# A change to a kernel

A Trainium2 kernel in raw Bass. Each change is traced through the code before it is run; then its result is given, and at the end why.

## The inputs

From the reference program:

~~~python
D_MODEL = 1024
BATCH = 1
SEQ = 256
DEPTH = 1
N_HEADS = 8
HEAD_DIM = 64
ATTN_WIDTH = N_HEADS * HEAD_DIM
MOBA_BLOCK = 256
MOBA_TOPK = 3
MOBA_Q_CHUNK = 64
POOL_WINDOWS = (2, 4, 8, 16)
POOL_GROUPS = len(POOL_WINDOWS)
POOL_WIDTH = D_MODEL // 2
POOL_GROUP_WIDTH = POOL_WIDTH // POOL_GROUPS
N_BRANCHES = 2
IN_WIDTH = 3 * ATTN_WIDTH + POOL_WIDTH + N_BRANCHES * D_MODEL
REL_BUCKETS = 32
REL_MAX_DIST = 128
N_EXPERT_GROUPS = 4
EXPERTS_PER_GROUP = 8
N_EXPERTS = N_EXPERT_GROUPS * EXPERTS_PER_GROUP
EXPERT_TOPK = 2
D_EXPERT = D_MODEL // 2
N_MOD = 6
EPS = 1e-6
NEG_INF = -1e30
DEPTH_2 = 2
HGRN_WIDTH = D_MODEL // 4
HGRN_HEADS = HGRN_WIDTH // HEAD_DIM
HGRN_CHUNK = 64
FOURIER_WIDTH = D_MODEL // 4
FOURIER_GROUPS = FOURIER_WIDTH // HEAD_DIM
ATTN_WIDTH_2 = D_MODEL // 2
ATTN_HEADS = ATTN_WIDTH_2 // HEAD_DIM
MIX_WIDTH = HGRN_WIDTH + FOURIER_WIDTH + ATTN_WIDTH_2
DILATED_PATTERNS = ((128, 1), (512, 4), (2048, 16))
ROPE_THETA = 10000.0
D_FF = 4 * D_MODEL
def setup_inputs(seed=0):
    out = dict(first_inputs(seed))
    for name, value in second_inputs(seed + 1).items():
        if name != "x":
            out[name + "_2"] = value
    return out
def setup_inputs(seed=0):
    import zlib
    import numpy as np
    out = dict(_drawn_inputs(seed))
    spreads = {}
    factors = {'norm1_g': 3.507,
     'b_gate': 8.0,
     'rel_bias': 2.692,
     'b_router_group': 8.0,
     'b_router_expert': 6.841,
     'attn_norm_w_2': 3.903,
     'hgrn_lower_bounds_2': 4.699,
     'final_norm_w_2': 2.698}
    for name, (base, spread) in spreads.items():
        noise = np.random.default_rng([zlib.crc32(name.encode()), seed]).standard_normal(out[name].shape)
        drawn = base * np.exp(spread * noise) if base else spread * noise
        out[name] = jnp.asarray(drawn.astype(out[name].dtype))
    for name, factor in factors.items():
        out[name] = (out[name] * factor).astype(out[name].dtype)
    return out
~~~

## The kernel

This version passes the check below. Parts that the changes do not touch are left out, as marked.

~~~python
import concourse.bass as bass
import concourse.mybir as mybir
import numpy as np
from concourse.alu_op_type import AluOpType as ALU
F32 = mybir.dt.float32
I32 = mybir.dt.int32
ACT = mybir.ActivationFunctionType
AX = mybir.AxisListType
P = 128
D = 1024
S = 256
KC = D // P
ST = S // P
HEADS, DH = 8, 64
EPS = 1e-6
NEG = -1e30
WINDOWS = (2, 4, 8, 16)
BUCKETS = 32
GROUPS, PER_GROUP = 4, 8
NE = GROUPS * PER_GROUP
SLOTS = 64
CAP = SLOTS
DE = 512
EC = DE // P
DEPTH2 = 2
LEVELS = (64, 32, 16, 8, 4, 2, 1)
NL = len(LEVELS) + 1
DFF = 4096
TILE = 2048
R = 12
T_ADA, T_IN, T_BRANCH, T_OUT = 24, 16, 4, 4
T_EXPERT = 6
T_LAYER = 12 + 4 + 16 + 16
N_TILES = T_ADA + T_IN + T_BRANCH + T_OUT + NE * T_EXPERT + DEPTH2 * T_LAYER
PRM = {}
_o = 0
for _n, _w in (("b_ada", 48), ("g1", 8), ("b_gate", 16), ("pool_scale", 4), ("g2", 8), ("gf", 8),
               ("c", 8), ("gf2", 8), ("layer", DEPTH2 * 16), ("lb_raw", DEPTH2 * 4), ("b_router", 36),
               ("w_router", 8 * 36), ("pool_w", 4 * 128)):
    PRM[_n] = (_o, _o + _w)
    _o += _w
N_PRM = _o
CST = {}
_o = 0
for _n, _w in (("ident", P), ("ones", P), ("headones", P), ("perm", P), ("invf", 1),
               ("first4", 4), ("first32", NE), ("lnmask", ST * S), ("dft_c", 2 * P),
               ("dft_t", 2 * ST * S), ("pool_a", 4 * ST * S), ("hmask", 2 * NL * P)):
    CST[_n] = (_o, _o + _w)
    _o += _w
N_CST = _o
NB_ROW = 3 * P
def constants():
    c = np.zeros((P, N_CST), np.float32)
    pos, row = np.arange(S), np.arange(P)
    def put(name, a):
        lo, hi = CST[name]
        c[:, lo:hi] = np.asarray(a, np.float64).reshape(P, hi - lo).astype(np.float32)
    put("ident", np.eye(P))
    put("ones", np.ones((P, P)))
    put("headones", (row[:, None] // DH == row[None] // DH))
    perm = np.zeros((P, P))
    for m in row:
        if m % DH < DH // 2:
            perm[m + DH // 2, m] = -1.0
        else:
            perm[m - DH // 2, m] = 1.0
    put("perm", perm)
    inv = np.float32(10000.0) ** (-np.arange(0, DH, 2, dtype=np.float32) / np.float32(DH))
    put("invf", inv[row % (DH // 2)])
    put("first4", np.broadcast_to(GROUPS - np.arange(GROUPS), (P, GROUPS)))
    put("first32", np.broadcast_to(NE - np.arange(NE), (P, NE)))
    dist = np.abs(pos[:, None] - pos[None])
    count = (dist <= 64) * 1 + (dist % 4 == 0) * 1 + (dist % 16 == 0) * 1
    ln = np.where(count > 0, np.log(np.maximum(count, 1)), NEG)
    put("lnmask", ln.reshape(ST, P, S).transpose(1, 0, 2))
    k = np.arange(DH)
    ang = 2 * np.pi * ((k[:, None] * k[None]) % DH) / DH
    blk = np.kron(np.eye(2), np.cos(ang)), np.kron(np.eye(2), np.sin(ang))
    put("dft_c", np.stack(blk, 1) / np.sqrt(DH))
    ang = 2 * np.pi * ((pos[:, None] * pos[None]) % S) / S
    dt = np.stack([np.cos(ang), -np.sin(ang)]) / np.sqrt(S)
    put("dft_t", dt.reshape(2, ST, P, S).transpose(2, 0, 1, 3))
    m = np.zeros((P, 2, NL, P))
    for n, h in enumerate(LEVELS):
        same = row[:, None] // (2 * h) == row[None] // (2 * h)
        left, right = row // h % 2 == 0, row // h % 2 == 1
        m[:, 0, n] = same & left[:, None] & right[None]
        m[:, 1, n] = same & right[:, None] & left[None]
    m[:, :, NL - 1] = np.eye(P)[:, None]
    put("hmask", m)
    a = np.zeros((4, S, S))
    for g, w in enumerate(WINDOWS):
        for t in pos:
            lo = max(t + 1 - w, 0)
            a[g, lo:t + 1, t] = 1.0 / (t + 1 - lo)
            a[g, t, t] -= 1.0
    put("pool_a", a.reshape(4, ST, P, S).transpose(2, 0, 1, 3))
    return c
def slot_constants():
    row = np.arange(P)
    tri = (row[:, None] < row[None]).astype(np.float32)
    slots = np.arange(SLOTS, dtype=np.float32)
    return np.concatenate([tri, np.broadcast_to(slots, (P, SLOTS))], 1)
def bias_table():
    m = np.arange(NB_ROW)
    n = np.maximum(m - (P - 1), 0)
    nf = np.maximum(n, 1).astype(np.float32)
    big = 16 + (np.log(nf / np.float32(16)) / np.float32(np.log(8.0)) * np.float32(16)).astype(np.int32)
    b = np.where(n < 16, n, np.minimum(big, BUCKETS - 1))
    t = np.zeros((BUCKETS + 1, NB_ROW), np.float32)
    past = m >= P - 1
    t[b[past], m[past]] = 1.0
    t[BUCKETS, ~past] = NEG
    return t
T_EXP = T_ADA + T_IN + T_BRANCH + T_OUT
T_LAYERS = T_EXP + NE * T_EXPERT
PAIRS = NE // 2
SEMS = ("x_in prm_in cst_in tab_in pos_in row_out bias_in mask_in slots_in result_out slots_freed "
        "cact_ready ada_acc ada_summed squares recip root h_scaled h_shifted trig_ready rope_ready lb_diff lb_exp lb_step "
        "dve_step route_exp_in route_exp_out picked most_known zero_ready x_moe "
        "row_max row_exp prob mixed1 "
        "mix_half o_half col_a col_b pick_ready pickw_ready gathered x_act x_dve gy_act gy_dve "
        "silu_done act_ready act_turned a_copied put_turned put_ready scattered "
        "over_ready over_filled over_diag over_cb over_cbs over_gate over_up over_silu over_mul over_a over_done over_h "
        "sig_ready forget log_in log_f keys cum_ready "
        "ex_in ex_out decay tmp_masked at_ready o_square o_scaled hg_ready rot_a rot_ready hid_relu hid_ready").split()
class Count:
    def __init__(self, sem):
        self.sem, self.n = sem, 0
    def up(self, ins):
        ins.then_inc(self.sem, 1)
        self.n += 1
        return ins
class Use:
    def __init__(self, n, use, ap):
        self.n, self.use, self.ap = n, use, ap
class G:
    def __init__(self, nc, ctx, dram, out):
        self.nc, self.dram, self.out = nc, dram, out
        sem = lambda n: ctx.enter_context(nc.semaphore(n))
        self.s = {n: sem(n) for n in SEMS}
        self.slot_filled = [sem(f"slot_filled_{i}") for i in range(R)]
        self.bank_full = [sem(f"bank_full_{i}") for i in range(8)]
        self.bank_free = [sem(f"bank_free_{i}") for i in range(8)]
        self.step = Count(self.s["dve_step"])
        self.at = {}
        self.fills = [0] * 8
        self.turn = 0
        self.owed = 0
        fix = lambda n, cols, dt=F32: ctx.enter_context(nc.sbuf_tensor(n, [P, cols], dt))
        self.ring = [fix(f"ring{i}", TILE) for i in range(R)]
        self.x_t, self.h_t = fix("x", KC * S), fix("h", KC * S)
        self.x, self.h = (t[:, :].rearrange("p (k t) -> p k t", k=KC) for t in (self.x_t, self.h_t))
        self.prm = fix("prm", N_PRM)
        self.cst = fix("cst", CST["pool_a"][0])
# ... lines 156 to 163 left out
        self.bank = [ctx.enter_context(nc.psum_tensor(f"bank{i}", [P, 512], F32)) for i in range(8)]
    def area(self, name, cols, dt=F32):
        off = (self.top + 31) // 32 * 32
        t = self.nc.alloc_sbuf_tensor_at(name, [P, cols], dt, offset=off)
        self.top = off + cols * 4
        assert self.top <= self.nc.sbuf_usable_end, (name, self.top)
        return t
    def chunks(self, name, n):
        return self.area(name, n * S)[:, :].rearrange("p (c t) -> p c t", c=n)
    def p(self, name, a=0, n=None):
        lo, hi = PRM[name]
        return self.prm[:, lo + a:(lo + a + n) if n is not None else hi]
    def c(self, name, a=0, n=None):
        lo, hi = CST[name]
        if name == "hmask":
            return self.pool_a[:, a:a + n]
        return self.cst[:, lo + a:(lo + a + n) if n is not None else hi]
    def take(self, e, key, n=None):
        if n is None:
            n = self.turn % 8
            self.turn += 1
        u = self.at[key] = Use(n, self.fills[n], self.bank[n][:, :])
        self.idle(e, n)
        self.fills[n] += 1
        return u
    def idle(self, e, n):
        if self.fills[n]:
            e.wait_ge(self.bank_free[n], self.fills[n])
    def full(self, e, *key):
        u = self.at[key]
        e.wait_ge(self.bank_full[u.n], u.use + 1)
        return u.ap
    def read(self, key, ins):
        return ins.then_inc(self.bank_free[self.at[key].n], 1)
    def evac(self, e, *key):
        u = self.at[key]
        e.wait_ge(self.bank_free[u.n], u.use + 1)
    def last(self, u, ins):
        return ins.then_inc(self.bank_full[u.n], 1)
    def filled(self, e, t):
        e.wait_ge(self.slot_filled[t % R], 16 * (t // R + 1))
        return self.ring[t % R]
    def hand_back(self, ins):
        if self.owed:
            ins.then_inc(self.s["slots_freed"], 1)
            self.owed -= 1
        return ins
    def after(self, e):
        if self.step.n:
            e.wait_ge(self.step.sem, self.step.n)
class Attn:
    def __init__(self, name, number, q, k, v, add, causal, out, pbuf, ptbuf, qk_ready, v_ready, first_score):
        self.name, self.base, self.q, self.k, self.v = name, 16 * number, q, k, v
        self.add, self.causal, self.out, self.pbuf, self.ptbuf = add, causal, out, pbuf, ptbuf
        self.qk_ready, self.v_ready, self.first_score = qk_ready, v_ready, first_score
    def keys(self, qt):
        return (qt + 1) * P if self.causal else S
    def pieces(self):
        return [(kt, qt) for kt in range(ST) for qt in range(ST) if not (self.causal and kt > qt)]
def memory(g):
    g.top = g.base
    g.bias = g.area("bias", HEADS * 384)
    q = g.area("q1", 4 * S)
    k_off = g.top
    k, u = (g.area(n, 4 * S) for n in ("k1", "u1"))
    v_off = g.top
    v = g.area("v1", 4 * S)
    g.q3, g.k3 = (t[:, :].rearrange("p (c t) -> p c t", c=4) for t in (q, k))
    g.v3, g.u3 = (t[:, :].rearrange("p (s f) -> p s f", s=ST) for t in (v, u))
    g.gate = g.area("gate", 16 * S)
    g.gate3 = g.gate[:, :].rearrange("p (c t) -> p c t", c=16)
    g.att = g.chunks("att1", 4)
    g.pol = g.q3
    g.pbuf = [g.area(f"p1_{i}", S)[:, :] for i in range(8)]
    g.ptbuf = [g.area(f"pt1_{i}", 2 * S)[:, :] for i in range(4)]
    g.rs, g.scr = g.area("rs1", S)[:, :], g.area("scr1", S)[:, :]
    mod_off = g.top
    g.mod, g.mod1 = g.area("mod", 48), g.area("mod1", 48)
    g.cact, g.sc1, g.sc2 = (g.area(n, KC) for n in ("cact", "sc1", "sc2"))
    g.rb = g.area("rb", 8)
    g.acc = [g.area(f"ada_acc{n}", 256) for n in range(2)]
    g.tab, g.row, g.tab_neg = (g.gate[:, 2048 + n * NB_ROW:2048 + (n + 1) * NB_ROW] for n in range(3))
    g.sq = g.gate[:, 0:KC * S].rearrange("p (k t) -> p k t", k=KC)
    g.top = k_off
    W = NE + 2
    g.z = g.area("z", ST * 36)[:, :].rearrange("p (s f) -> p s f", s=ST)
    g.rt = {n: g.area("rt_" + n, ST * NE) for n in ("comb", "sel", "one", "tmp", "p1", "p2", "picked", "over")}
    g.rt_g, g.rt_goh = g.area("rt_g", ST * GROUPS), g.area("rt_goh", ST * GROUPS)
    g.rt_m = g.area("rt_m", 16 * ST)
    rank, comb2 = g.area("rank", ST * W), g.area("comb2", ST * W)
    g.rank, g.comb = (a[:, :].rearrange("p (s e) -> p s e", s=ST) for a in (rank, comb2))
    g.rank_all, g.comb_all = rank, comb2
    g.over = g.rt["over"][:, :].rearrange("p (s e) -> p s e", s=ST)
    g.cnt_f = g.area("cnt_f", 1)
    g.slot_cst = g.area("slot_cst", P + SLOTS)
    g.zero = g.area("zero", 512)
    assert g.top <= v_off
    g.top = g.base
    g.x_s, g.a_s, g.act = g.area("x_s", KC * 2 * SLOTS), g.area("a_s", EC * 2 * SLOTS), g.area("act", DE)
    g.gy = [g.area(f"gy{n}", D) for n in range(2)]
    assert g.top <= k_off
    g.top = v_off
    g.pick, g.pickw = (g.area(n, ST * 2 * SLOTS) for n in ("pick", "pickw"))
    g.put = [g.area(f"put{n}", S) for n in range(2)]
    assert g.top <= mod_off
    g.h_tok = g.h_t[:, :].rearrange("p (s d) -> p s d", s=ST)
    g.iota = g.slot_cst[:, P:P + SLOTS]
    g.over_act = g.gate[:, 0:1024].rearrange("p (c t) -> p c t", c=EC)
    g.over_dg = g.gate[:, 3072:3072 + 2 * P]
    g.over_cbs = g.gate[:, 3328:3328 + S]
    g.top = g.base
    g.sq2 = g.chunks("sq2", 8)
    g.rs2, g.scr2 = g.area("rs2", S)[:, :], g.area("scr2", S)[:, :]
    hid_off = g.top + 256
    g.aq, g.sg, g.kk, g.cum, g.gs = (g.chunks(n, w) for n, w in (("aq", 2), ("sg", 4), ("kk", 4), ("cum", 4), ("gs", 2)))
# ... lines 279 to 289 left out
def first_attention(g):
    def add(hd, qt):
        o = hd * P if qt == 0 else HEADS * P + hd * S
        return g.bias[:, o:o + (qt + 1) * P][:, ::-1]
    def qk_ready(e, c):
        g.evac(e, "qk", c)
        g.evac(e, "qk", 4 + c)
    def v_ready(e):
        g.evac(e, "vu", 1, 1)
    def first_score(e):
        e.wait_ge(g.s["bias_in"], 32)
        e.wait_ge(g.s["rope_ready"], 2)
    return Attn("a", 0, g.q3, g.k3, g.v3, add, True, g.att, g.pbuf, g.ptbuf, qk_ready, v_ready, first_score)
def layer_attention(g, l):
    def qk_ready(e, c):
        e.wait_ge(g.s["rot_ready"], 4 * l + 3 + c // 2)
    def v_ready(e):
        g.evac(e, "av", l, 2, 1)
    def first_score(e):
        e.wait_ge(g.s["mask_in"], 16)
        g.full(e, "o", l, 1)
    pbuf = [g.m_all[:, i * S:(i + 1) * S] for i in range(8)]
    ptbuf = [g.m_all[:, (8 + 2 * i) * S:(10 + 2 * i) * S] for i in range(4)]
    return Attn("b%d" % l, 1 + l, g.cq, g.ck, g.cv, lambda hd, qt: g.c("lnmask", qt * S, S), False, g.mix[:, 4:8, :],
                pbuf, ptbuf, qk_ready, v_ready, first_score)
def ada_tile(n):
    return n if n < 8 else 8 + 2 * (n - 8)
def in_tile(j):
    return 9 + 2 * j
def layer_tile(l, j):
    return T_LAYERS + l * T_LAYER + j
def slot_free(sp, g, t):
    old = t - R
    if old < 0:
        return
    if T_EXP <= old < T_LAYERS:
        n = old - T_EXP
        sp.wait_ge(g.s["col_b" if n % 2 else "col_a"], n // 2 + 1)
    else:
        sp.wait_ge(g.s["slots_freed"], old + 1 if old < T_EXP else old + 1 - (T_LAYERS - T_EXP))
# ... lines 330 to 349 left out
def pe_norm(e, g, n, sq):
    u = g.take(e, ("ss", n))
    for k in range(KC):
        e.wait_ge(g.s["squares"], KC * n + k + 1)
        ins = e.matmul(u.ap[:, 0:S], g.c("ones"), sq[:, k, :], start=k == 0, stop=k == KC - 1)
        if k < KC - 1:
            g.hand_back(ins)
    g.last(u, ins)
def h_ready(e, g, n, k):
    e.wait_ge(g.s["h_shifted" if n < 2 else "h_scaled"], KC * n + k + 1)
def pe_chunk(e, g, key, w, j, width, kc, acts, ready):
    u = g.take(e, key)
    for k in range(kc):
        ready(k)
        ins = e.matmul(u.ap[:, 0:S], w[:, k * width + j * P:k * width + (j + 1) * P], acts[:, k, :], start=k == 0, stop=k == kc - 1)
        if k < kc - 1:
            g.hand_back(ins)
    g.last(u, ins)
def pe_tokens(e, g, key, w, acts, ready):
    for tt in range(ST):
        u = g.take(e, (*key, tt))
        for k in range(KC):
            ready(k)
            ins = e.matmul(u.ap[:, 0:256], acts[:, k, tt * P:(tt + 1) * P], w[:, k * 256:(k + 1) * 256], start=k == 0, stop=k == KC - 1)
            if k < KC - 1:
                g.hand_back(ins)
        g.last(u, ins)
def pe_scores(e, g, A, c):
    for j in range(2):
        for qt in range(ST):
            lo, nk = DH * j, A.keys(qt)
            u = g.take(e, (A.name, "s", c, j, qt))
            A.qk_ready(e, c)
            g.last(u, e.matmul(u.ap[:, 0:nk], A.q[lo:lo + DH, c, qt * P:(qt + 1) * P], A.k[lo:lo + DH, c, 0:nk], start=True, stop=True))
def pe_turn(e, g, A, c):
    for j in range(2):
        u = g.take(e, (A.name, "t", c, j))
        e.wait_ge(g.s["prob"], A.base + 4 * c + 2 * j + 2)
        for n, (kt, qt) in enumerate(A.pieces()):
            pr = A.pbuf[(4 * c + 2 * j + qt) % 8]
            ins = e.transpose(u.ap[:, n * P:(n + 1) * P], pr[:, kt * P:(kt + 1) * P], g.c("ident"))
        g.last(u, ins)
def pe_mix(e, g, A, c):
    u = g.take(e, (A.name, "m", c))
    A.v_ready(e)
    w = P if A.causal else S
    for j in range(2):
        pt, hd, lo = A.ptbuf[(2 * c + j) % 4], 2 * c + j, DH * j
        g.evac(e, A.name, "t", c, j)
        e.matmul(u.ap[lo:lo + DH, 0:S], A.v[:, 0, hd * DH:(hd + 1) * DH], pt[:, 0:S], start=True, stop=False)
        ins = e.matmul(u.ap[lo:lo + DH, S - w:S], A.v[:, 1, hd * DH:(hd + 1) * DH], pt[:, S:S + w], start=False, stop=True)
        if j == 0:
            ins.then_inc(g.s["mix_half"], 1)
    g.last(u, ins)
def pe_attention_step(e, g, A, c):
    if c < 4:
        pe_scores(e, g, A, c)
    if 1 <= c <= 4:
        pe_turn(e, g, A, c - 1)
    if 2 <= c <= 5:
        pe_mix(e, g, A, c - 2)
def pe_ada(e, g, n, ap):
    e.wait_ge(g.s["ada_acc"], n + 1)
    g.hand_back(e.matmul(ap[:, 0:1], g.acc[n % 2][:, 0:P], g.c("ones", 0, 1), start=True, stop=True))
    ins = e.matmul(ap[:, 1:2], g.acc[n % 2][:, P:2 * P], g.c("ones", 0, 1), start=True, stop=True)
    g.owed += 1
    return ins
def pe_ada_step(e, g, n):
    u = g.take(e, ("ada", n))
    g.last(u, pe_ada(e, g, n, u.ap[:, 0:2]))
def pe_first(e, g, A):
    for n in ("x_in", "prm_in", "cst_in"):
        e.wait_ge(g.s[n], 16)
    u = g.take(e, ("row",))
    e.wait_ge(g.s["tab_in"], 48)
    g.last(u, e.matmul(u.ap[0:HEADS, 0:NB_ROW], g.rb[0:BUCKETS, 0:HEADS], g.tab[0:BUCKETS, :], start=True, stop=True))
    pe_norm(e, g, 0, g.sq)
    u = g.take(e, ("mod0",))
    for n in range(8):
        ins = pe_ada(e, g, n, u.ap[:, 2 * n:2 * n + 2])
        if n < 7:
            ins.then_inc(g.s["ada_summed"], 1)
    g.last(u, ins)
    ready = lambda k: h_ready(e, g, 0, k)
    for j in range(4):
        w = g.filled(e, in_tile(j))
        for jj in range(2):
            pe_chunk(e, g, ("qk", 2 * j + jj), w, jj, 256, KC, g.h, ready)
        g.owed += 1
        pe_ada_step(e, g, 8 + j)
    for j in range(4):
        w = g.filled(e, in_tile(4 + j))
        pe_tokens(e, g, ("vu", j), w, g.h, ready)
        g.owed += 1
        pe_ada_step(e, g, 12 + j)
    pe_attention_step(e, g, A, 0)
    for j in range(8):
        w = g.filled(e, in_tile(8 + j))
        for jj in range(2):
            pe_chunk(e, g, ("gate", 2 * j + jj), w, jj, 256, KC, g.h, ready)
        g.owed += 1
        pe_ada_step(e, g, 16 + j)
        pe_attention_step(e, g, A, j + 1)
    for gr in range(4):
        u = g.take(e, ("dif", gr))
        g.evac(e, "vu", 3, 1)
        e.wait_ge(g.s["pos_in"], 32)
        for tt in range(ST):
            o = (gr * ST + tt) * S
            ins = e.matmul(u.ap[:, 0:S], g.u3[:, tt, gr * P:(gr + 1) * P], g.pool_a[:, o:o + S], start=tt == 0, stop=tt == ST - 1)
        g.last(u, ins)
        u = g.take(e, ("pol", gr))
        g.evac(e, "dif", gr)
        g.last(u, e.matmul(u.ap[:, 0:S], g.p("pool_w", gr * P, P), g.pbuf[gr], start=True, stop=True))
    for j in range(2):
        w = g.filled(e, T_ADA + T_IN + j)
        for jj in range(4):
            pe_chunk(e, g, ("attn", 4 * j + jj), w, jj, 512, 4, g.att, lambda k: g.evac(e, "a", "m", k))
        g.owed += 1
    for j in range(2):
        w = g.filled(e, T_ADA + T_IN + 2 + j)
        for jj in range(4):
            pe_chunk(e, g, ("pool", 4 * j + jj), w, jj, 512, 4, g.pol, lambda k: g.evac(e, "pol", k))
        g.owed += 1
    for j in range(4):
        w = g.filled(e, T_ADA + T_IN + T_BRANCH + j)
        for jj in range(2):
            pe_chunk(e, g, ("out", 2 * j + jj), w, jj, 256, KC, g.h, lambda k: e.wait_ge(g.s["mixed1"], k + 1))
        g.owed += 1
    pe_norm(e, g, 1, g.sq)
def pe_route(e, g):
    for tt in range(ST):
        u = g.take(e, ("z", tt))
        for k in range(KC):
            h_ready(e, g, 1, k)
            ins = e.matmul(u.ap[:, 0:36], g.h[:, k, tt * P:(tt + 1) * P], g.p("w_router", k * 36, 36), start=k == 0, stop=k == KC - 1)
        g.last(u, ins)
    tri, ones = g.slot_cst[:, 0:P], g.c("ones")
    p3 = g.rt["picked"][:, :].rearrange("p (s e) -> p s e", s=ST)
    u = g.take(e, ("rank",))
    e.wait_ge(g.s["picked"], 1)
    e.wait_ge(g.s["slots_in"], 16)
    e.matmul(u.ap[:, 0:NE], tri, p3[:, 0, :], start=True, stop=True)
    e.matmul(u.ap[:, NE:2 * NE], ones, p3[:, 0, :], start=True, stop=False)
    e.matmul(u.ap[:, NE:2 * NE], tri, p3[:, 1, :], start=False, stop=True)
    e.matmul(u.ap[:, 2 * NE:3 * NE], ones, p3[:, 0, :], start=True, stop=False)
    g.last(u, e.matmul(u.ap[:, 2 * NE:3 * NE], ones, p3[:, 1, :], start=False, stop=True))
def pe_turn_all(e, g, key, src, group, ready):
    for n in range(4):
        u = g.take(e, (key, n), n)
        for j, blk in enumerate(group(n)):
            ready()
            ins = e.transpose(u.ap[:, j * P:(j + 1) * P], src(*blk), g.c("ident"))
        g.last(u, ins)
def pe_gather(e, g, bank):
    for k in range(KC):
        for tt in range(ST):
            ins = e.matmul(g.bank[bank + k // 4][:, (k % 4) * P:(k % 4 + 1) * P], g.h_tok[:, tt, k * P:(k + 1) * P],
                           g.pick[:, tt * P:(tt + 1) * P], start=tt == 0, stop=tt == 1)
        if k % 4 == 3:
            ins.then_inc(g.s["gathered"], 1)
def pe_columns(e, g, tile, bank, blocks, stat, first, last):
    pair = [g.filled(e, tile + ex) for ex in range(2)]
    for m in range(blocks):
        for ex in range(2):
            ins = e.matmul(g.bank[bank][ex * SLOTS:(ex + 1) * SLOTS, :], stat(m)[:, ex * SLOTS:(ex + 1) * SLOTS],
                           pair[ex][:, m * 512:(m + 1) * 512], start=first and m == 0, stop=last and m == blocks - 1)
            if m == blocks - 1:
                ins.then_inc(g.s["col_b" if ex else "col_a"], 1)
def pe_scatter(e, g, p):
    gy, put = g.gy[p % 2], g.put[p % 2]
    for oc in range(KC):
        ins = e.matmul(g.bank[4 + oc // 2][:, (oc % 2) * S:(oc % 2 + 1) * S], gy[:, oc * P:(oc + 1) * P], put[:, :],
                       start=False, stop=False, skip_group_check=True)
    ins.then_inc(g.s["scattered"], 1)
def pe_experts(e, g):
# ... lines 526 to 528 left out
    for n in range(4):
        g.idle(e, 4 + n)
        e.matmul(g.bank[4 + n][:, :], g.zero[:, 0:P], g.zero[:, :], start=True, stop=True)
    pe_turn_all(e, g, "h_tok", lambda k, tt: g.h[:, k, tt * P:(tt + 1) * P], lambda n: [(4 * (n % 2) + j, n // 2) for j in range(4)],
                lambda: None)
# ... lines 534 to 537 left out
    for p in range(PAIRS):
# ... lines 539 to 560 left out
        e.wait_ge(s["a_copied"], p + 1)
        pe_columns(e, g, tile + 8, b, EC, lambda m: g.a_s[:, m * P:(m + 1) * P], True, True)
        e.wait_ge(s["put_ready"], p + 1)
        pe_columns(e, g, tile + 10, b + 1, EC, lambda m: g.a_s[:, m * P:(m + 1) * P], True, True)
    e.wait_ge(s["gy_act"], PAIRS)
    e.wait_ge(s["gy_dve"], PAIRS)
    pe_scatter(e, g, PAIRS - 1)
def pe_over(e, g):
# ... lines 569 to 571 left out
    with e.If(most > CAP):
# ... lines 573 to 580 left out
        with e.Fori(0, NE) as i:
            e.wait_ge(s["over_diag"], i * 2 + 2)
            for tt in range(ST):
                ins = e.matmul(g.bank[0][:, tt * P:(tt + 1) * P], g.c("ones"), g.over_dg[:, tt * P:(tt + 1) * P], start=True, stop=True)
            ins.then_inc(s["over_cb"], 1)
            e.wait_ge(s["over_filled"], i * 96 + 96)
# ... lines 587 to 597 left out
            for oc in range(KC):
                for k in range(EC):
                    c = k * 512 + (oc % 4) * P
                    ins = e.matmul(g.bank[4 + oc // 2][:, (oc % 2) * S:(oc % 2 + 1) * S], g.ring[4 + oc // 4][:, c:c + P], g.over_act[:, k, :],
                                   start=False, stop=False, skip_group_check=True)
            ins.then_inc(s["over_done"], 1)
def pe_layer(e, g, l, A):
# ... lines 605 to 607 left out
    def project(tile, oc):
        w = g.filled(e, layer_tile(l, tile))
        for jj in range(2):
            pe_chunk(e, g, ("in", l, oc + jj), w, jj, 256, KC, g.h, ready)
        g.owed += 1
    def tokens(tile, j):
        w = g.filled(e, layer_tile(l, tile))
        pe_tokens(e, g, ("av", l, j), w, g.h, ready)
        g.owed += 1
# ... lines 617 to 629 left out
    tokens(10, 1)
    u = g.take(e, ("os", l))
    e.wait_ge(s["o_square"], 2 * l + 2)
    for c in range(2):
        ins = e.matmul(u.ap[:, c * S:(c + 1) * S], g.c("headones"), g.tmp4[:, c, :], start=True, stop=True)
    g.last(u, ins)
    tokens(11, 2)
    for c in range(2):
        for tt in range(ST):
            u = g.take(e, ("V", l, c, tt))
            g.evac(e, "in", l, 8 + c)
            g.last(u, e.matmul(u.ap[:, 0:S], g.uT[:, c, tt * P:(tt + 1) * P], g.c("dft_c"), start=True, stop=True))
    for c in range(2):
        u = g.take(e, ("four", l, c))
        for tt in range(ST):
            g.evac(e, "V", l, c, tt)
        for n in range(4):
            part, tt = n // 2, n % 2
            ins = e.matmul(u.ap[:, 0:S], g.V[:, tt, c, part * P:(part + 1) * P], g.c("dft_t", (part * ST + tt) * S, S), start=n == 0, stop=n == 3)
        g.last(u, ins)
    for n in range(8):
        src = g.cq if n < 4 else g.ck
        if n % 2 == 0:
            u = g.take(e, ("rot", l, n // 2))
        g.evac(e, "in", l, 10 + n)
        ins = e.matmul(u.ap[:, (n % 2) * S:(n % 2 + 1) * S], g.c("perm"), src[:, n % 4, :], start=True, stop=True)
        if n % 2 == 1:
            g.last(u, ins)
    for c in range(6):
        pe_attention_step(e, g, A, c)
    def mixed_ready(k):
        if k < 2:
            e.wait_ge(s["hg_ready"], l + 1)
        elif k < 4:
            g.evac(e, "four", l, k - 2)
        else:
            g.evac(e, A.name, "m", k - 4)
    for j in range(4):
        w = g.filled(e, layer_tile(l, 12 + j))
        for jj in range(2):
            pe_chunk(e, g, ("lout", l, 2 * j + jj), w, jj, 256, KC, g.mix, mixed_ready)
        g.owed += 1
    pe_norm(e, g, 4 + 2 * l, g.sq2)
    for j in range(16):
        w = g.filled(e, layer_tile(l, 16 + j))
        for jj in range(2):
            pe_chunk(e, g, ("up", l, 2 * j + jj), w, jj, 256, KC, g.h, lambda k: h_ready(e, g, 4 + 2 * l, k))
# ... lines 677 to 712 left out
def pe_hgrn_out(e, g, l):
    for c in range(2):
# ... lines 715 to 720 left out
        for j in range(2):
# ... lines 722 to 731 left out
            if j == 0:
                ins.then_inc(g.s["o_half"], 1)
        g.last(u, ins)
def pe_program(e, g):
    A = first_attention(g)
    pe_first(e, g, A)
    pe_route(e, g)
    pe_experts(e, g)
    pe_over(e, g)
    e.wait_ge(g.s["x_moe"], KC)
    pe_norm(e, g, 2, g.sq)
    for l in range(DEPTH2):
        pe_layer(e, g, l, layer_attention(g, l))
    pe_norm(e, g, 7, g.sq2)
def act_norm(e, g, n, x, ready, sq, rs, scr):
    for k in range(KC):
        ready(k)
        e.activation(sq[:, k, :], x[:, k, :], ACT.Square).then_inc(g.s["squares"], 1)
    e.wait_ge(g.s["recip"], n + 1)
    e.activation(rs, scr, ACT.Sqrt).then_inc(g.s["root"], 1)
def act_shift(e, g, n, shift):
    for k in range(KC):
        e.wait_ge(g.s["h_scaled"], KC * n + k + 1)
        e.activation(g.h[:, k, :], g.h[:, k, :], ACT.Identity, bias=shift[:, k:k + 1]).then_inc(g.s["h_shifted"], 1)
def act_attention_step(e, g, A, c):
    if c < 4:
# ... lines 758 to 769 left out
        ps = g.full(e, A.name, "m", c - 2)
        e.wait_ge(g.s["mix_half"], A.base // 4 + c - 1)
        g.read((A.name, "m", c - 2), e.copy(A.out[:, c - 2, :], ps[:, 0:S]))
def act_first(e, g, A):
# ... lines 774 to 776 left out
    e.dma_start(g.tab[0:BUCKETS, :], g.dram["tab"][0:BUCKETS, :]).then_inc(s["tab_in"], 16)
    e.dma_start(g.tab_neg[0:HEADS, :], g.dram["tab"][BUCKETS:BUCKETS + 1, :].to_broadcast([HEADS, NB_ROW])).then_inc(s["tab_in"], 16)
    e.dma_start(g.rb[0:BUCKETS, :], g.dram["rel"]).then_inc(s["tab_in"], 16)
    e.dma_start(g.pool_a[:, :], g.dram["cst"][:, a0:a1]).then_inc(s["pos_in"], 16)
    e.dma_start(g.posi[:, :], g.dram["pos"].to_broadcast([P, S])).then_inc(s["pos_in"], 16)
    for n in ("x_in", "prm_in", "cst_in"):
        e.wait_ge(s[n], 16)
    e.activation(g.cact[:, :], g.p("c"), ACT.Silu).then_inc(s["cact_ready"], 1)
    act_norm(e, g, 0, g.x, lambda k: None, g.sq, g.rs, g.scr)
    g.evac(e, "mod0")
    act_shift(e, g, 0, g.mod[:, 0:8])
    r, r2, e0 = g.pbuf[2], g.pbuf[3], g.pbuf[4][:, 4:12]
    e.wait_ge(s["trig_ready"], 1)
    e.activation(g.rope[:, 0:S], r2, ACT.Sin).then_inc(s["rope_ready"], 1)
    e.activation(g.rope[:, S:2 * S], r, ACT.Sin).then_inc(s["rope_ready"], 1)
    e.wait_ge(s["lb_diff"], 1)
    e.activation(e0, e0, ACT.Exp).then_inc(s["lb_exp"], 1)
    for oc in range(8):
        ps = g.full(e, "qk", oc)
# ... lines 796 to 798 left out
    for j in range(8):
        for oc in (2 * j, 2 * j + 1):
            ps = g.full(e, "gate", oc)
            g.read(("gate", oc), e.activation(g.gate3[:, oc, :], ps[:, 0:S], ACT.Sigmoid, bias=g.p("b_gate", oc, 1)))
        act_attention_step(e, g, A, j + 1)
    for gr in range(4):
        ps = g.full(e, "dif", gr)
        g.read(("dif", gr), e.copy(g.pbuf[gr], ps[:, 0:S]))
        ps = g.full(e, "pol", gr)
# ... lines 808 to 813 left out
        ps = g.full(e, "h_tok", n)
# ... lines 815 to 849 left out
def act_layer(e, g, l, A):
    s = g.s
    if l == 0:
        act_norm(e, g, 3, g.x, lambda k: e.wait_ge(s["h_scaled"], KC * 2 + k + 1), g.sq2, g.rs2, g.scr2)
    else:
        act_norm(e, g, 5, g.x, lambda k: g.evac(e, "down", 0, k), g.sq2, g.rs2, g.scr2)
    def evict(oc):
        ps = g.full(e, "in", l, oc)[:, 0:S]
        if oc < 2:
            g.read(("in", l, oc), e.activation(g.aq[:, oc, :], ps, ACT.Silu))
        elif oc < 4:
            g.read(("in", l, oc), e.activation(g.gs[:, oc - 2, :], ps, ACT.Silu))
        elif oc < 8:
            g.read(("in", l, oc), e.activation(g.sg[:, oc - 4, :], ps, ACT.Sigmoid))
        elif oc < 10:
            g.read(("in", l, oc), e.copy(g.uT[:, oc - 8, :], ps))
        else:
            g.read(("in", l, oc), e.copy((g.cq if oc < 14 else g.ck)[:, (oc - 10) % 4, :], ps))
    def tokens(j):
        for tt in range(ST):
            ps = g.full(e, "av", l, j, tt)[:, 0:256]
            dst = g.av[:, tt, :] if j == 0 else g.cv[:, tt, (j - 1) * 256:j * 256]
            g.read(("av", l, j, tt), e.copy(dst, ps))
# ... lines 873 to 889 left out
        ps = g.full(e, "o", l, c)[:, 0:S]
# ... lines 891 to 896 left out
    e.wait_ge(s["o_scaled"], 2 * l + 1)
    e.activation(inv, g.tmp4[:, 2:4, :], ACT.Sqrt).then_inc(s["root"], 1)
    tokens(2)
    for c in range(2):
# ... lines 901 to 905 left out
        ps = g.full(e, "four", l, c)[:, 0:S]
# ... lines 907 to 912 left out
        ps = g.full(e, "up", l, oc)[:, 0:S]
        g.read(("up", l, oc), e.activation(g.hid[:, oc, :], ps, ACT.Relu))
def act_decay(e, g, l, dr):
    for lv in range(NL):
        u = NL * (2 * l + dr) + lv
        X = g.mix[:, 2 * (u % 2):2 * (u % 2) + 2, :]
        e.wait_ge(g.s["ex_in"], 2 * u + 2)
        e.activation(X, X, ACT.Exp).then_inc(g.s["ex_out"], 1)
def act_far(e, g, l, dr):
    for c in range(2):
        for j in range(2):
            ps = g.full(e, "AL", l, dr, c, j)[:, 0:P]
            g.read(("AL", l, dr, c, j), e.copy(g.AL[:, 4 * dr + 2 * c + j, :], ps))
def act_program(e, g):
    A = first_attention(g)
# ... lines 928 to 939 left out
    for n in range(2):
        cols = slice(n * 4 * S, (n + 1) * 4 * S)
        e.wait_ge(g.s["h_scaled"], KC * 7 + 4 * n + 4)
        e.dma_start(g.out[:, cols], g.h_t[:, cols]).then_inc(g.s["result_out"], 16)
    e.wait_ge(g.s["result_out"], 32)
def dve_inv(e, g, key, ps, scr, n, scaled, done):
    ins = e.tensor_scalar(scr, ps, 1.0 / n, EPS, ALU.mult, ALU.add)
    g.read(key, ins)
    g.evac(e, *key)
    e.reciprocal(scr, scr).then_inc(g.s[done], 1)
def dve_norm(e, g, n, scale, h, rs, scr):
    ps = g.full(e, "ss", n)
    dve_inv(e, g, ("ss", n), ps[:, 0:S], scr, D, None, "recip")
def dve_scale(e, g, n, scale, h, rs, roots):
    e.wait_ge(g.s["root"], roots)
    for k in range(KC):
        e.scalar_tensor_tensor(out=h[:, k, :], in0=g.x[:, k, :], scalar=scale[:, k:k + 1], in1=rs, op0=ALU.mult,
                               op1=ALU.mult).then_inc(g.s["h_scaled"], 1)
def dve_scores(e, g, A, c):
    for j in range(2):
        for qt in range(ST):
            s = 4 * c + 2 * j + qt
            nk, hd = A.keys(qt), 2 * c + j
            pr = A.pbuf[s % 8][:, 0:nk]
            m, total = g.small[:, 2 * s:2 * s + 1], g.small[:, 2 * s + 1:2 * s + 2]
            if s == 0:
                A.first_score(e)
            if s >= 8:
                g.full(e, A.name, "t", c - 2, j)
            ps = g.full(e, A.name, "s", c, j, qt)
            g.read((A.name, "s", c, j, qt), e.scalar_tensor_tensor(out=pr, in0=ps[:, 0:nk], scalar=DH ** -0.5, in1=A.add(hd, qt),
                                                                   op0=ALU.mult, op1=ALU.add))
            g.evac(e, A.name, "s", c, j, qt)
            e.tensor_reduce(m, pr, AX.X, ALU.max, negate=True).then_inc(g.s["row_max"], 1)
            e.wait_ge(g.s["row_exp"], A.base + s + 1)
            g.step.up(e.reciprocal(total, total))
            g.after(e)
            e.tensor_scalar(pr, pr, total, None, ALU.mult).then_inc(g.s["prob"], 1)
def dve_ada(e, g, n):
    w = g.filled(e, ada_tile(n))
    o = g.acc[n % 2][:, :]
    e.wait_ge(g.s["cact_ready"], 1)
    if 2 <= n <= 8:
        e.wait_ge(g.s["ada_summed"], n - 1)
    elif n == 9:
        g.full(e, "mod0")
    elif n > 9:
        g.full(e, "ada", n - 2)
    g.step.up(e.tensor_scalar(o, w[:, 0:256], g.cact[:, 0:1], None, ALU.mult))
    for k in range(1, KC):
        g.after(e)
        ins = e.scalar_tensor_tensor(out=o, in0=w[:, k * 256:(k + 1) * 256], scalar=g.cact[:, k:k + 1], in1=o, op0=ALU.mult, op1=ALU.add)
        if k < KC - 1:
            g.step.up(ins)
    ins.then_inc(g.s["ada_acc"], 1)
def dve_ada_bias(e, g, key, c0, m):
    ps = g.full(e, *key)
    g.read(key, e.tensor_tensor(g.mod[:, c0:c0 + m], ps[:, 0:m], g.p("b_ada", c0, m), ALU.add))
def dve_first(e, g, A):
    s, step = g.s, g.step
    for n in ("x_in", "prm_in", "cst_in"):
        e.wait_ge(s[n], 16)
    e.wait_ge(s["tab_in"], 48)
    ps = g.full(e, "row")
    g.read(("row",), e.tensor_tensor(g.row[0:HEADS, :], ps[0:HEADS, 0:NB_ROW], g.tab_neg[0:HEADS, :], ALU.add))
    dve_norm(e, g, 0, None, g.h, g.rs, g.scr)
    for n in range(8):
        dve_ada(e, g, n)
    dve_ada_bias(e, g, ("mod0",), 0, 16)
    g.evac(e, "mod0")
    step.up(e.tensor_scalar(g.mod1[:, 8:16], g.mod[:, 8:16], 1.0, None, ALU.add))
    g.after(e)
    step.up(e.tensor_tensor(g.sc1[:, :], g.mod1[:, 8:16], g.p("g1"), ALU.mult))
    g.after(e)
    dve_scale(e, g, 0, g.sc1, g.h, g.rs, 1)
    dve_constants(e, g)
    for j in range(4):
        dve_ada(e, g, 8 + j)
        dve_ada_bias(e, g, ("ada", 8 + j), 16 + 2 * j, 2)
    for j in range(4):
        dve_ada(e, g, 12 + j)
        for tt in range(ST):
            ps = g.full(e, "vu", j, tt)
            g.read(("vu", j, tt), e.tensor_copy((g.v3 if j < 2 else g.u3)[:, tt, (j % 2) * 256:(j % 2 + 1) * 256], ps[:, 0:256]))
        dve_ada_bias(e, g, ("ada", 12 + j), 24 + 2 * j, 2)
    dve_scores(e, g, A, 0)
    for j in range(8):
        dve_ada(e, g, 16 + j)
        dve_ada_bias(e, g, ("ada", 16 + j), 32 + 2 * j, 2)
        if j < 3:
            dve_scores(e, g, A, j + 1)
    g.evac(e, "ada", 23)
    step.up(e.tensor_scalar(g.mod1[:, 16:48], g.mod[:, 16:48], 1.0, None, ALU.add))
    mixed = g.h
    g.evac(e, "gate", 15)
    for oc in range(KC):
        ps = g.full(e, "attn", oc)
        g.read(("attn", oc), e.tensor_tensor(mixed[:, oc, :], g.gate3[:, oc, :], ps[:, 0:S], ALU.mult))
    for oc in range(KC):
        ps = g.full(e, "pool", oc)
        g.read(("pool", oc), e.tensor_tensor(g.gate3[:, 8 + oc, :], g.gate3[:, 8 + oc, :], ps[:, 0:S], ALU.mult))
        g.evac(e, "pool", oc)
        g.evac(e, "attn", oc)
        e.tensor_tensor(mixed[:, oc, :], mixed[:, oc, :], g.gate3[:, 8 + oc, :], ALU.add).then_inc(s["mixed1"], 1)
    for oc in range(KC):
        ps = g.full(e, "out", oc)
# ... lines 1046 to 1052 left out
def dve_constants(e, g):
# ... lines 1054 to 1061 left out
    def d(ins):
        step.up(ins)
        g.after(e)
# ... lines 1065 to 1076 left out
    d(e.tensor_scalar(r, r, pi, -pi, ALU.min, ALU.max))
    e.tensor_scalar(r2, r2, pi, -pi, ALU.min, ALU.max).then_inc(s["trig_ready"], 1)
    lb, raw = g.lb, g.p("lb_raw")
    m, e0, total = lbs[:, 0:4], lbs[:, 4:12], lbs[:, 12:16]
    d(e.tensor_tensor(m, raw[:, 0:4], raw[:, 4:8], ALU.max))
    d(e.tensor_tensor(e0[:, 0:4], raw[:, 0:4], m, ALU.subtract))
    e.tensor_tensor(e0[:, 4:8], raw[:, 4:8], m, ALU.subtract).then_inc(s["lb_diff"], 1)
    e.wait_ge(s["lb_exp"], 1)
    d(e.tensor_tensor(total, e0[:, 0:4], e0[:, 4:8], ALU.add))
    d(e.reciprocal(total, total))
# ... lines 1087 to 1093 left out
def dve_route(e, g):
# ... lines 1095 to 1097 left out
    v3 = lambda a: a[:, :].rearrange("p (s e) -> p s e", s=ST)
    bc = lambda a, n: a.unsqueeze(2).to_broadcast([P, ST, n])
    stat = [g.rt_m[:, n * ST:(n + 1) * ST] for n in range(16)]
    m, total, e1, pg, fi, df, w1, w2 = stat[0:8]
# ... lines 1102 to 1104 left out
    def d(ins):
        step.up(ins)
        g.after(e)
    for tt in range(ST):
        ps = g.full(e, "z", tt)
        g.read(("z", tt), e.tensor_tensor(z[:, tt, :], ps[:, 0:36], g.p("b_router"), ALU.add))
        g.evac(e, "z", tt)
    zg = z[:, :, 0:GROUPS]
    first4 = g.c("first4").unsqueeze(1).to_broadcast([P, ST, GROUPS])
    first32 = g.c("first32").unsqueeze(1).to_broadcast([P, ST, NE])
    d(e.tensor_reduce(m, zg, AX.X, ALU.max))
    d(e.tensor_tensor(goh3, zg, bc(m, GROUPS), ALU.is_equal))
    d(e.tensor_tensor(goh3, goh3, first4, ALU.mult))
    d(e.tensor_reduce(e1, goh3, AX.X, ALU.max))
    d(e.tensor_tensor(goh3, goh3, bc(e1, GROUPS), ALU.is_equal))
# ... lines 1120 to 1122 left out
    d(e.reciprocal(pg, total))
    oh4 = goh3.unsqueeze(3).to_broadcast([P, ST, GROUPS, PER_GROUP])
    for tt in range(ST):
        zt = z[:, tt, GROUPS:36].rearrange("p (n e) -> p n e", n=GROUPS)
# ... lines 1127 to 1129 left out
    for n in range(2):
        oh = (one, tmp)[n]
        d(e.tensor_reduce(tops[n], v3(sel), AX.X, ALU.max))
        d(e.tensor_tensor(v3(oh), v3(sel), bc(tops[n], NE), ALU.is_equal))
        d(e.tensor_tensor(v3(oh), v3(oh), first32, ALU.mult))
        d(e.tensor_reduce(fis[n], v3(oh), AX.X, ALU.max))
        d(e.tensor_tensor(v3(oh), v3(oh), bc(fis[n], NE), ALU.is_equal))
# ... lines 1137 to 1155 left out
    ps = g.full(e, "rank")
# ... lines 1157 to 1166 left out
def dve_picks(e, g, p, dst, weighted, done):
    for tt in range(ST):
        for j in range(2):
            o, ex = dst[:, (2 * tt + j) * SLOTS:(2 * tt + j + 1) * SLOTS], 2 * p + j
            if weighted:
                ins = e.tensor_scalar(o, g.iota, g.rank[:, tt, ex:ex + 1], g.comb[:, tt, ex:ex + 1], ALU.is_equal, ALU.mult)
            else:
                ins = e.tensor_scalar(o, g.iota, g.rank[:, tt, ex:ex + 1], None, ALU.is_equal)
    ins.then_inc(g.s[done], 1)
def dve_experts(e, g):
    s = g.s
    for n in (1, 3):
        ps = g.full(e, "h_tok", n)
# ... lines 1180 to 1185 left out
    for p in range(PAIRS):
        b = 2 * (p % 2)
        if p:
            e.wait_ge(s["put_turned"], p)
        dve_picks(e, g, p, g.pickw, True, "pickw_ready")
        for n in ("col_a", "col_b"):
            e.wait_ge(s[n], 6 * p + 4)
# ... lines 1193 to 1221 left out
def dve_layer(e, g, l, A):
# ... lines 1223 to 1228 left out
    for n in range(4):
# ... lines 1230 to 1234 left out
        e.tensor_scalar(g.sg[:, n, :], g.sg[:, n, :], 2.0 ** -64, None, ALU.max).then_inc(s["log_in"], 1)
    lead = g.c("ones", 0, 1).to_broadcast([P, S])
    e.wait_ge(s["log_f"], l + 1)
    for n in range(4):
# ... lines 1239 to 1246 left out
    ps = g.full(e, "os", l)[:, 0:2 * S].rearrange("p (c t) -> p c t", c=2)
    dve_inv(e, g, ("os", l), ps, g.tmp4[:, 2:4, :], DH, None, "o_scaled")
    e.wait_ge(s["root"], 5 + 3 * l)
    e.tensor_tensor(o, o, inv, ALU.mult).then_inc(s["o_scaled"], 1)
    e.wait_ge(s["o_scaled"], 2 * l + 2)
    g.evac(e, "in", l, 3)
    e.tensor_tensor(g.mix[:, 0:2, :], o, g.gs, ALU.mult).then_inc(s["hg_ready"], 1)
    cos, sin = (g.rope[:, o:o + S].unsqueeze(1).to_broadcast([P, 2, S]) for o in (0, S))
    for n in range(4):
        c = 2 * (n % 2)
        s2, r2 = (g.cq if n < 2 else g.ck)[:, c:c + 2, :], g.kk[:, 2 * (n % 2):2 * (n % 2) + 2, :]
        ps = g.full(e, "rot", l, n)
# ... lines 1259 to 1266 left out
        ps = g.full(e, "lout", l, oc)
# ... lines 1268 to 1274 left out
        ps = g.full(e, "down", l, oc)
# ... lines 1276 to 1322 left out
def dve_program(e, g):
    A = first_attention(g)
# ... lines 1325 to 1330 left out
        ps = g.bank[4 + k // 2][:, (k % 2) * S:(k % 2 + 1) * S]
# ... lines 1332 to 1340 left out
def pool_program(e, g):
    s = g.s
    g.evac(e, "row")
    e.dma_start(g.dram["row"], g.row[0:HEADS, :]).then_inc(s["row_out"], 16)
    e.wait_ge(s["row_out"], 16)
    for qt in range(ST):
        nk = (qt + 1) * P
        src = bass.AP(g.dram["row"].tensor, 0, [[1, P], [NB_ROW, HEADS], [1, nk]])
# ... lines 1349 to 1359 left out
        def _(e):
            pe_program(e, g)
        @block.vector
        def _(e):
            dve_program(e, g)
        @block.scalar
        def _(e):
            act_program(e, g)
        @block.gpsimd
        def _(e):
            pool_program(e, g)
        @block.sync
        def _(e):
            sp_program(e, g)
def kernel(**inputs):
# ... lines 1375 to 1379 left out
    def cols(w, width):
        k, n = w.shape
        return w.reshape(k // P, P, n // width, width).transpose(2, 1, 0, 3).reshape(-1, P, (k // P) * width)
# ... lines 1383 to 1392 left out
    for l in range(DEPTH2):
        w = a["w_in_2"][l]
        W = 256
# ... lines 1396 to 1405 left out
    def put(name, v):
        lo, hi = PRM[name]
        prm[:, lo:hi] = v.reshape(P, hi - lo)
# ... lines 1409 to 1426 left out
    dram = {k: nc.dram_tensor("in_" + k, v.shape, mybir.dt.from_np(v.dtype), kind="ExternalInput").ap() for k, v in arrays.items()}
    dram["row"] = nc.dram_tensor("bias_rows", (HEADS, NB_ROW), F32, kind="Internal").ap()
    out = nc.dram_tensor("out", (P, KC * S), F32, kind="ExternalOutput").ap()
# ... lines 1430 to 1435 left out
~~~

## The check

Each version is built for the chip and then run in the instruction-level simulator with its race detector on. The run must end, and the outputs must be finite and agree with the reference within bounds. A version can fail by a data race, a semaphore race, a deadlock, NaN or inf, wrong values, a read of memory that it has not written, or a refusal by the build. The simulator fills memory that was never written with NaN and refuses most reads of bytes that still belong to an earlier tile. The race detector takes semaphore waits and drains, with what follows from them, as order. Queue order serves between TensorE's matmuls and transposes, except in the row-tile case below; on another engine it does not order a compute instruction's write after an earlier compute instruction's read, whatever the distance. It also counts as data races, when nothing orders them, two engines on one PSUM bank and 32-partition quadrant, reads included; two matmuls from different row tiles of one tiling mode into one bank and quadrant; and two Pool instructions in which different Q7 cores both read or both write the same 16 partitions, the cores being counted from each operand's start partition. A wait on an engine's compute instruction covers its earlier compute instructions. Most reads of SBUF or PSUM bytes last written under another tensor's name are refused, padding included.

## Change 1, to the kernel above

~~~diff
--- before.py
+++ after.py
@@ -43,7 +43,7 @@
 CST = {}
 _o = 0
 for _n, _w in (("ident", P), ("ones", P), ("headones", P), ("perm", P), ("invf", 1),
-               ("first4", 4), ("first32", NE), ("lnmask", ST * S), ("dft_c", 2 * P),
+               ("every32", 1), ("first4", 4), ("first32", NE), ("lnmask", ST * S), ("dft_c", 2 * P),
                ("dft_t", 2 * ST * S), ("pool_a", 4 * ST * S), ("hmask", 2 * NL * P)):
     CST[_n] = (_o, _o + _w)
     _o += _w
@@ -67,6 +67,7 @@
     put("perm", perm)
     inv = np.float32(10000.0) ** (-np.arange(0, DH, 2, dtype=np.float32) / np.float32(DH))
     put("invf", inv[row % (DH // 2)])
+    put("every32", row % 32 == 0)
     put("first4", np.broadcast_to(GROUPS - np.arange(GROUPS), (P, GROUPS)))
     put("first32", np.broadcast_to(NE - np.arange(NE), (P, NE)))
     dist = np.abs(pos[:, None] - pos[None])
@@ -116,7 +117,7 @@
 T_LAYERS = T_EXP + NE * T_EXPERT
 PAIRS = NE // 2
 SEMS = ("x_in prm_in cst_in tab_in pos_in row_out bias_in mask_in slots_in result_out slots_freed "
-        "cact_ready ada_acc ada_summed squares recip root h_scaled h_shifted trig_ready rope_ready lb_diff lb_exp lb_step "
+        "cact_ready cact_spread ada_rows ada_acc ada_summed squares recip root h_scaled h_shifted trig_ready rope_ready lb_diff lb_exp lb_step "
         "dve_step route_exp_in route_exp_out picked most_known zero_ready x_moe "
         "row_max row_exp prob mixed1 "
         "mix_half o_half col_a col_b pick_ready pickw_ready gathered x_act x_dve gy_act gy_dve "
@@ -239,6 +240,7 @@
     g.rs, g.scr = g.area("rs1", S)[:, :], g.area("scr1", S)[:, :]
     mod_off = g.top
     g.mod, g.mod1 = g.area("mod", 48), g.area("mod1", 48)
+    g.spread = g.gate[:, 3328:3328 + KC * 32].rearrange("p (k r) -> p k r", k=KC)
     g.cact, g.sc1, g.sc2 = (g.area(n, KC) for n in ("cact", "sc1", "sc2"))
     g.rb = g.area("rb", 8)
     g.acc = [g.area(f"ada_acc{n}", 256) for n in range(2)]
@@ -408,10 +410,22 @@
         pe_turn(e, g, A, c - 1)
     if 2 <= c <= 5:
         pe_mix(e, g, A, c - 2)
+def pe_ada_rows(e, g, n):
+    w = g.filled(e, ada_tile(n))
+    u = g.take(e, ("rows", n), 6 + n % 2)
+    e.wait_ge(g.s["cact_spread"], 1)
+    for m in range(2):
+        for q in range(4):
+            k = 2 * q + m
+            ins = e.matmul(u.ap[32 * q:32 * q + 32, 0:256], g.spread[:, k, :], w[:, k * 256:(k + 1) * 256], start=m == 0, stop=m == 1)
+            if m == 1 and q < 3:
+                ins.then_inc(g.s["ada_rows"], 1)
+    g.last(u, ins)
 def pe_ada(e, g, n, ap):
     e.wait_ge(g.s["ada_acc"], n + 1)
-    g.hand_back(e.matmul(ap[:, 0:1], g.acc[n % 2][:, 0:P], g.c("ones", 0, 1), start=True, stop=True))
-    ins = e.matmul(ap[:, 1:2], g.acc[n % 2][:, P:2 * P], g.c("ones", 0, 1), start=True, stop=True)
+    col = g.c("every32") if n < 8 else g.c("ones", 0, 1)
+    g.hand_back(e.matmul(ap[:, 0:1], g.acc[n % 2][:, 0:P], col, start=True, stop=True))
+    ins = e.matmul(ap[:, 1:2], g.acc[n % 2][:, P:2 * P], col, start=True, stop=True)
     g.owed += 1
     return ins
 def pe_ada_step(e, g, n):
@@ -425,7 +439,10 @@
     g.last(u, e.matmul(u.ap[0:HEADS, 0:NB_ROW], g.rb[0:BUCKETS, 0:HEADS], g.tab[0:BUCKETS, :], start=True, stop=True))
     pe_norm(e, g, 0, g.sq)
     u = g.take(e, ("mod0",))
+    pe_ada_rows(e, g, 0)
     for n in range(8):
+        if n < 7:
+            pe_ada_rows(e, g, n + 1)
         ins = pe_ada(e, g, n, u.ap[:, 2 * n:2 * n + 2])
         if n < 7:
             ins.then_inc(g.s["ada_summed"], 1)
@@ -978,8 +995,7 @@
 def dve_ada(e, g, n):
     w = g.filled(e, ada_tile(n))
     o = g.acc[n % 2][:, :]
-    e.wait_ge(g.s["cact_ready"], 1)
-    if 2 <= n <= 8:
+    if n == 8:
         e.wait_ge(g.s["ada_summed"], n - 1)
     elif n == 9:
         g.full(e, "mod0")
@@ -992,6 +1008,14 @@
         if k < KC - 1:
             g.step.up(ins)
     ins.then_inc(g.s["ada_acc"], 1)
+def dve_ada_rows(e, g, n):
+    ps = g.full(e, "rows", n)
+    e.wait_ge(g.s["ada_rows"], 3 * (n + 1))
+    if n >= 2:
+        e.wait_ge(g.s["ada_summed"], n - 1)
+    g.read(("rows", n), e.tensor_copy(g.acc[n % 2][:, :], ps[:, 0:256]))
+    g.evac(e, "rows", n)
+    e.sem_inc(g.s["ada_acc"], 1)
 def dve_ada_bias(e, g, key, c0, m):
     ps = g.full(e, *key)
     g.read(key, e.tensor_tensor(g.mod[:, c0:c0 + m], ps[:, 0:m], g.p("b_ada", c0, m), ALU.add))
@@ -999,12 +1023,14 @@
     s, step = g.s, g.step
     for n in ("x_in", "prm_in", "cst_in"):
         e.wait_ge(s[n], 16)
+    e.wait_ge(s["cact_ready"], 1)
+    e.tensor_copy(g.spread, g.cact[:, :].unsqueeze(2).to_broadcast([P, KC, 32])).then_inc(s["cact_spread"], 1)
     e.wait_ge(s["tab_in"], 48)
     ps = g.full(e, "row")
     g.read(("row",), e.tensor_tensor(g.row[0:HEADS, :], ps[0:HEADS, 0:NB_ROW], g.tab_neg[0:HEADS, :], ALU.add))
     dve_norm(e, g, 0, None, g.h, g.rs, g.scr)
     for n in range(8):
-        dve_ada(e, g, n)
+        dve_ada_rows(e, g, n)
     dve_ada_bias(e, g, ("mod0",), 0, 16)
     g.evac(e, "mod0")
     step.up(e.tensor_scalar(g.mod1[:, 8:16], g.mod[:, 8:16], 1.0, None, ALU.add))
~~~

### Trace

1. The diff, hunk by hunk.
   - CST gains "every32", one column after "invf", and later columns shift by one.
   - `constants()` fills it with `row % 32 == 0`.
   - SEMS gains `cact_spread` and `ada_rows`.
   - `g.spread` is a view of `g.gate` columns 3328 to 3584, as [128, 8, 32].
   - `pe_ada_rows` is new: it reads ring tile n and writes bank 6 or 7. `pe_ada` uses the new column for n < 8.
   - `pe_first` calls rows(0), then, for n < 7, rows(n+1) ahead of ada(n).
   - `dve_ada` loses the `cact_ready` wait, and its `ada_summed` wait remains only at n == 8.
   - `dve_ada_rows` is new: a PSUM copy to `g.acc`, then `sem_inc` of `ada_acc`.
   - `dve_first` waits on `cact_ready`, writes `g.spread`, and loops over the new function.

2. Constants and space. The columns before "pool_a" were 512+1+4+32+512+256+1024 = 2341, so 9364 bytes; now there are 2342, so 9368. The next multiple of 32 is 9376 for both, and `area` rounds to 32. The growth is 4 bytes. The limit cannot be summed, because lines 156 to 163 and 279 to 289 are left out. `put` reshapes a 128-long vector to (128, 1), which matches width 1. All printed readers go through `CST`, so the shift carries. Nothing here points to a refusal.

3. Does `g.spread` overlap live bytes? `g.sq` is gate 0 to 2048. `tab`, `row` and `tab_neg` are 2048 to 3200. Columns 3328 to 3584 are clear of them, and are exactly `gate3[:, 13, :]`. They lie in the tensor `gate`, so the name is the same. `over_cbs` uses them much later. ACT overwrites chunk 13 only after `g.full(e, "gate", oc)`. That fill comes from a PE matmul queued behind every rows matmul, so PE reads finish first, and PE itself waited on `cact_spread`, which orders the DVE write before ACT's.

4. First write of spread. `e.wait_ge(s["cact_ready"], 1)` precedes `tensor_copy(g.spread, g.cact...broadcast)`. ACT increments `cact_ready` on the Silu, before `act_norm`. The copy covers all 8×32 columns on 128 partitions, fp32, SBUF to SBUF, with a stride-0 input. PE waits `cact_spread` ≥ 1 before its first read. No unwritten byte is read.

5. Arithmetic. In `pe_ada_rows`, q = 0..3 and m = 0..1 give k = 2q+m, so k covers 0..7 once. The stationary operand is [128, 32] and the moving one [128, 256], K = 128. The output sits at partitions 32q to 32q+32, a legal column tile. Each of the 32 rows in quadrant q holds the partition sum of `cact[p,k]*w[p,k*256+c]` over its two k. `tensor_copy` puts this in acc; `pe_ada` multiplies by a column that is one at rows 0, 32, 64 and 96. The total is the sum over all k and p, the old result. For n ≥ 8 acc holds unsummed partitions and `g.c("ones", 0, 1)` still applies. Values agree apart from fp32 rounding order.

6. Accumulation flags. The order is m = 0 for q = 0..3 with start, then m = 1 without. Four groups are open in one bank at once; does a later start destroy an earlier one? The Trainium skill's PSUM page says `first_mm` clears the bank times the quadrants written and that groups in different quadrants are independent. Each q is one whole quadrant of 32 rows, so no padding partitions are involved. All operands start at partition 0 with K = 128, so there is a single row tile and the rule against different row tiles in one bank is not touched.

7. Banks. Turn order: "row" bank 0, "ss" bank 1, "mod0" bank 2. Explicit takes use 6 and 7 without moving `turn`. `mod0` remains open in bank 2 while rows go to 6 and 7. Bank 6: n = 0 has fills 0, no wait. n = 2: `idle` waits `bank_free[6]` ≥ 1, met by the copy of rows 0. n = 6 waits 3. Later, qk 0 and 1 take banks 3 and 4, ada 8 takes 5, and qk 2 takes 6 with a wait for 4; each rows use increments once, so 4 arrives. DVE reads bank 6 or 7 after `bank_full` and `ada_rows`, while PE writes the other one or bank 2. No collision.

8. Completion of the four quadrants. The q < 3 matmuls of m = 1 increment `ada_rows`, three per n; q = 3 increments `bank_full`. DVE waits for `3*(n+1)`: n = 0 is 3, n = 3 is 12, n = 7 is 24. PE may already have run rows(n+1), raising the count, but the increments come from one queue, whose matmuls, by the skill, complete in program order. The threshold therefore always means the same three matmuls.

9. Trips for deadlock. PE: rows(0), rows(1), then ada(0) waits `ada_acc` ≥ 1. DVE: copy rows 0 to acc[0], `evac`, `sem_inc`: 1. Rows 1 to acc[1]: 2. DVE rows 2 waits `ada_summed` ≥ 1, given by ada(0). PE at n = 1: rows(2) needs copy 0, done; ada(1) needs `ada_acc` 2, done. Middle, n = 4: PE rows(5) needs copy 3, ada(4) needs 5; DVE copy 4 needs `ada_summed` 3, from ada(2). Last: copy 7 needs 6, from ada(5); ada(7) needs 8 and fills `mod0`. No cycle. Before the loop, PE's "row" and norm matmuls do not depend on rows, and DVE takes both first.

10. The `sem_inc`. A trailing sequencer increment is not a completion signal by itself. Here `g.evac(e, "rows", n)` stands before it and waits for `bank_free` ≥ use+1, an increment attached to that copy. So acc is written before `ada_acc` rises. After eight such increments, `dve_ada(8)` raises it to 9 from the same queue, after the wait for `ada_summed` 7, which itself required seven. PE's thresholds n+1 stay unambiguous. The builder's `sem_inc` is not shown elsewhere in print.

11. Reuse of acc. Copy n overwrites acc read by ada(n-2): `ada_summed` ≥ n-1 marks ada(n-2), whose second matmul follows the first. n = 8 waits 7, hence ada(6), the last reader of acc[0]. n = 9 waits for `mod0`, hence ada(7). The narrowed condition covers everything removed, and the removed `cact_ready` wait is earlier in `dve_first`. Copy-after-copy on DVE is ordered by `evac`.

12. Ring slots. PE now reads tile n directly. `slots_freed` for tile n rises on the first matmul of ada(n+1), or for n = 7 on a qk matmul; both follow rows(n) on PE's queue. Order and count are unchanged, and the rows matmuls take no `hand_back`. Tile 12 cannot overwrite tile 0 early.

13. Weighing. No suspicion survived. The riskiest new access is PE's read of `g.acc` written by the PSUM copy and signalled by `sem_inc`; `g.evac(e, "rows", n)` closes it. Residual doubt lies in the builder's treatment of `sem_inc` and the unseen space total. The forecast is a pass.

Verdict before the run: it passes the check (chance of passing: 84 in 100).

### Result

The version passed the check. It also gave the right result on a Trainium2 chip.

## Why change 1 passed

A near version deadlocked:

~~~text
DeadlockException: Deadlock detected!
simulate(): machine quiescent with 5 timeline(s) still parked — deadlock:
  Core 0: PE waits for ACT, ACT waits for DVE, DVE waits for PE.
  The program has branches, so an instruction said to be still to come may never run.
  Core 0: PE is stuck at I-237 (EventSemaphore, just before kernel.py:420): bank_free_2 (Sem207) is 0 and must be >= 1. ACT I-9770 (TensorCopy, kernel.py:813) would add 1, but comes 19 instructions after I-9738, where ACT is stuck; 55 more instructions would add to it.
[cut]
~~~

From that version to this one:

~~~diff
--- before.py
+++ after.py
@@ -413,5 +413,5 @@
 def pe_ada_rows(e, g, n):
     w = g.filled(e, ada_tile(n))
-    u = g.take(e, ("rows", n))
+    u = g.take(e, ("rows", n), 6 + n % 2)
     e.wait_ge(g.s["cact_spread"], 1)
     for m in range(2):
~~~

The easiest place to break is the bank that each `("rows", n)` takes while `("mod0",)` is still open. `take` without a number uses `n = self.turn % 8`; "row", "ss" and "mod0" get banks 0, 1 and 2. `mod0` is filled only by the last `pe_ada` (n = 7) and freed only by `dve_ada_bias(e, g, ("mod0",), 0, 16)`, after all eight `dve_ada_rows`.

In the near version, `u = g.take(e, ("rows", n))` gave rows 0 to 7 the banks 3, 4, 5, 6, 7, 0, 1, 2. Rows 7 therefore waited for bank 2, which only its own completion could lead to freeing. The message matches: PE is stuck on `bank_free_2`, "is 0 and must be >= 1". Likely DVE waits for rows 7 and ACT for `g.evac(e, "mod0")`; the message does not name those waits. ACT I-9770 is a later reader of that bank, not the release that `mod0` lacks.

Here `u = g.take(e, ("rows", n), 6 + n % 2)` keeps rows in banks 6 and 7 and leaves `turn` alone. For its bank, rows n waits, from n = 2, only for the copy of rows n-2, which `g.read(("rows", n), ...)` in `dve_ada_rows` releases. The rule comes from the code: `idle` waits for the release of every earlier `take` of a bank.

The trace in hindsight. The forecast was right. Step 7 decided it: "`mod0` remains open in bank 2 while rows go to 6 and 7", with step 9's trips showing no cycle. Its bank counts hold when redone: bank 6 waits for 1 at n = 2, for 3 at n = 6 and for 4 at qk 2. The last step named the `g.acc` read signalled by `sem_inc` as riskiest; the near run shows bank choice was a tighter place. The result settles the two doubts left open, the builder's treatment of `sem_inc` and the space total resting on left-out lines, since the build was accepted and the run passed in the simulator and on a chip.

To carry over. When a change adds bank takes between the opening of a long-lived bank and its release, run the rotation by hand to see whether a new take lands on that still-open bank before the instruction that leads to its release.
